# A change to a kernel

A Trainium2 kernel in Tile. Each change is traced through the code before it is run; then its result is given, and at the end why.

## The inputs

From the reference program:

~~~python
D_MODEL = 1024
BATCH = 1
SEQ = 256
DEPTH = 2
D_POOL = D_MODEL // 2
POOL_WINDOWS = (2, 4, 8, 16)
N_POOL_GROUPS = len(POOL_WINDOWS)
POOL_GROUP = D_POOL // N_POOL_GROUPS
D_ATTN = D_MODEL // 2
HEAD_DIM = 64
N_HEADS = D_ATTN // HEAD_DIM
DILATED_PATTERNS = ((128, 1), (512, 4), (2048, 16))
Q_BLOCK = 128
D_IN = D_POOL + 3 * D_ATTN
D_FF = 2816
N_EXPERTS = 8
TOP_K = 2
D_FF_EXPERT = 3584
EPS = 1e-6
N_DENSE = (DEPTH + 1) // 2
N_MOE = DEPTH // 2
kernel_name = "hybrid_pool_dilated_attn_moe_block"
_drawn_inputs = setup_inputs
def setup_inputs(seed: int = 0) -> dict:
    key = jax.random.key(seed)
    ks = jax.random.split(key, 20)
    f32 = jnp.float32
    nrm = lambda k, shape, fan_in: jax.random.normal(k, shape, f32) * (fan_in ** -0.5)
    gain = lambda k, shape: 1.0 + 0.05 * jax.random.normal(k, shape, f32)
    return {
        "x": jax.random.normal(ks[0], (BATCH, SEQ, D_MODEL), f32),
        "norm_mix": gain(ks[1], (DEPTH, D_MODEL)),
        "w_in": nrm(ks[2], (DEPTH, D_MODEL, D_IN), D_MODEL),
        "w_pool": nrm(ks[3], (DEPTH, N_POOL_GROUPS, POOL_GROUP, POOL_GROUP), POOL_GROUP),
        "pool_scale": gain(ks[4], (DEPTH, D_POOL)),
        "attn_gain": gain(ks[5], (DEPTH, D_ATTN)),
        "w_out": nrm(ks[6], (DEPTH, D_MODEL, D_MODEL), D_MODEL),
        "norm_ffn": gain(ks[7], (DEPTH, D_MODEL)),
        "ffn_wg": nrm(ks[8], (N_DENSE, D_MODEL, D_FF), D_MODEL),
        "ffn_wu": nrm(ks[9], (N_DENSE, D_MODEL, D_FF), D_MODEL),
        "ffn_wd": nrm(ks[10], (N_DENSE, D_FF, D_MODEL), D_FF),
        "w_router": nrm(ks[11], (N_MOE, D_MODEL, N_EXPERTS), D_MODEL),
        "moe_wg": nrm(ks[12], (N_MOE, N_EXPERTS, D_MODEL, D_FF_EXPERT), D_MODEL),
        "moe_wu": nrm(ks[13], (N_MOE, N_EXPERTS, D_MODEL, D_FF_EXPERT), D_MODEL),
        "moe_wd": nrm(ks[14], (N_MOE, N_EXPERTS, D_FF_EXPERT, D_MODEL), D_FF_EXPERT),
        "final_norm": gain(ks[15], (D_MODEL,)),
    }
def setup_inputs(seed=0):
    import zlib
    import numpy as np
    out = dict(_drawn_inputs(seed))
    spreads = {}
    factors = {}
    for name, (base, spread) in spreads.items():
        noise = np.random.default_rng([zlib.crc32(name.encode()), seed]).standard_normal(out[name].shape)
        drawn = base * np.exp(spread * noise) if base else spread * noise
        out[name] = __import__('jax').numpy.asarray(drawn.astype(out[name].dtype))
    for name, factor in factors.items():
        out[name] = (out[name] * factor).astype(out[name].dtype)
    return out
~~~

## The kernel

This version passes the check below. Parts that the changes do not touch are left out, as marked.

~~~python
from contextlib import ExitStack
import numpy as np
import concourse.bass as bass
import concourse.tile as tile
from concourse import mybir
from concourse.bass import ds
from concourse._compat import with_exitstack
F32 = mybir.dt.float32
F32R = mybir.dt.float32r
BF16 = mybir.dt.bfloat16
I32 = mybir.dt.int32
AF = mybir.ActivationFunctionType
ALU = mybir.AluOpType
EngineType = mybir.EngineType
AX = mybir.AxisListType
P = 128
SEQ = 256
NT = 2
D = 1024
NK = 8
DEPTH = 2
NH = 8
HD = 64
NG = 4
D_FF = 2816
NFU = D_FF // 256
NE = 8
D_FFE = 3584
NC_E = D_FFE // 512
EPS = 1e-6
NEG = -1e30
PIECE = 2048
VROW = NH * 65 + 64
PAD = 16
HALF = PIECE // 2
RAW_BUFS = 9
MORE_BUFS = 3
SPLIT_BUFS = 4
LOOKAHEAD = 2
NO = NE - 1
NN = 3
HP = P // 2
WIDE_AHEAD = 3
G_MIX = 0
G_FFN = 16
G_POOL = 32
G_ATTN = 40
G_END = 48
C_ID = 0
C_GAIN = 128
C_CT = C_GAIN + G_END
C_BIAS = C_CT + 384
C_INV = C_BIAS + 384
C_TRI = C_INV + 64
C_TIE = C_TRI + 128
C_FIN = C_CT
C_IOTA = C_FIN + D
C_END = C_IOTA + 128
@with_exitstack
def hybrid_kernel(ctx: ExitStack, tc: tile.TileContext, x_d, cst_d, fin_d, router_d,
                  wpool_d, win_d, wout_d, ffn_d, moe_d, out_d):
    nc = tc.nc
    const = ctx.enter_context(tc.tile_pool(name="const", bufs=1))
    ring = ctx.enter_context(tc.tile_pool(name="ring", bufs=RAW_BUFS))
    small = ctx.enter_context(tc.tile_pool(name="small", bufs=2))
    work = ctx.enter_context(tc.tile_pool(name="work", bufs=2))
    ps = ctx.enter_context(tc.tile_pool(name="ps", bufs=2, space=bass.MemoryType.PSUM))
    xs = const.tile([P, NT, D], F32, name="xs")
    cst = const.tile([P, C_END], F32, name="cst")
    router = const.tile([P, NK, NE], F32, name="router")
    nc.scalar.dma_start(cst[:, 0:C_CT], cst_d[:, 0:C_CT])
    nc.sync.dma_start(xs[:, 0, :], x_d[0:P, :])
    gains = cst[:, C_GAIN:C_GAIN + G_END]
    ident = cst[:, C_ID:C_ID + P]
    junk = const.tile([P, 512], BF16, name="junk")
    half = const.tile([P, 1], F32, name="half")
# ... lines 77 to 80 left out
    def nm(s):
        uid[0] += 1
        return f"{s}_{uid[0]}"
    def bank(tag, bufs):
        return ps.tile([P, 512], F32, tag=tag, name=nm("ps" + tag), bufs=bufs)
    def bank_a():
        return bank("A", 4)
    def bank_s():
        return bank("S", 2)
    def bank_t():
        return bank("T", 2)
    more = []
    turn = [0]
    def raw_tile():
        i = turn[0]
        turn[0] += 1
        if more and i % (RAW_BUFS + MORE_BUFS) >= RAW_BUFS:
            return more[0].tile([P, PIECE], F32, tag="more", name=nm("raw"), bufs=MORE_BUFS)
        return ring.tile([P, PIECE], F32, tag="raw", name=nm("raw"), bufs=RAW_BUFS)
    class Split:
        def __init__(self, src, whole=True, dmas=1):
            self.raw = raw_tile()
            n = PIECE // dmas
            for i in range(dmas):
                nc.sync.dma_start(self.raw[:, i * n:(i + 1) * n], src[..., i * n:(i + 1) * n])
            self.parts = [None, None]
            if whole:
                for i in range(2):
                    self.part(i)
        def part(self, i):
            hi = ring.tile([P, HALF], F32R, tag="hi", name=nm("hi"), bufs=SPLIT_BUFS)
            lo = ring.tile([P, HALF], F32R, tag="lo", name=nm("lo"), bufs=SPLIT_BUFS)
            v = self.raw[:, i * HALF:(i + 1) * HALF]
            nc.scalar.activation(hi, v, AF.Copy)
            nc.vector.tensor_tensor(lo, v, hi.bitcast(F32), op=ALU.subtract)
            self.parts[i] = (hi, lo)
        def at(self, c0, n):
            i, c = divmod(c0, HALF)
            return tuple(v[:, c:c + n] for v in self.parts[i])
    stage = Split
    def mm3(out, x, w, first, last, x_moves=False):
        for i, (a, b) in enumerate(((x[0], w[0]), (x[1], w[0]), (x[0], w[1]))):
            lhs, rhs = (b, a) if x_moves else (a, b)
            nc.tensor.matmul(out, lhs, rhs, start=first and i == 0, stop=last and i == 2)
    def sumsq(ss, i, src, n):
        nc.scalar.activation(junk, src, AF.Square, scale=n ** -0.5, accum_out=ss[:, i:i + 1])
    def rstd_to(out, ss, parts):
        mean = small.tile([P, 1], F32, tag="mean", name=nm("mean"), bufs=4)
        if parts == 2:
            nc.vector.tensor_scalar(mean, ss[:, 0:1], ss[:, 1:2], EPS, op0=ALU.add, op1=ALU.add)
        else:
            nc.vector.tensor_scalar(mean, ss[:, 0:1], EPS, None, op0=ALU.add)
        nc.gpsimd.tensor_tensor(out, mean, half, op=ALU.pow)
    def new_ss():
        return small.tile([P, 2], F32, tag="ss", name=nm("ss"), bufs=4)
    def split_evac(*parts):
        for hi, lo, src, g in parts:
            if g is None:
                nc.scalar.activation(hi, src, AF.Copy)
            else:
                nc.scalar.activation(hi, src, AF.Copy, scale=g)
        for hi, lo, src, g in parts:
            if g is None:
                nc.vector.tensor_tensor(lo, src, hi.bitcast(F32), op=ALU.subtract)
            else:
                nc.vector.scalar_tensor_tensor(lo, src, g, hi.bitcast(F32), op0=ALU.mult, op1=ALU.subtract)
    def gain(base, k):
        return gains[:, base + k:base + k + 1]
    def turned(src, nk, hi, lo, k0, t, gbase):
        for kb in range(0, nk, 4):
            pt = bank_t()
            for k in range(4):
                nc.tensor.transpose(pt[:, k * P:(k + 1) * P], src[:, (kb + k) * P:(kb + k + 1) * P], ident)
            for k in range(4):
                split_evac((hi[:, k0 + kb + k, t * P:(t + 1) * P], lo[:, k0 + kb + k, t * P:(t + 1) * P],
                            pt[:, k * P:(k + 1) * P], gain(gbase, kb + k)))
    class Norm:
        def __init__(self):
            self.r = small.tile([P, NT], F32, tag="r", name=nm("r"), bufs=2)
        def of(self, t):
            return self.r[:, t:t + 1]
        def add(self, t, acc, prev):
            for nb in range(2):
                v = xs[:, t, nb * 512:(nb + 1) * 512]
                if prev is None:
                    nc.vector.tensor_tensor(v, v, acc[nb, t], op=ALU.add)
                else:
                    nc.vector.scalar_tensor_tensor(v, acc[nb, t], prev.of(t), v, op0=ALU.mult, op1=ALU.add)
        def stats(self, t):
            ss = new_ss()
            for nb in range(2):
                sumsq(ss, nb, xs[:, t, nb * 512:(nb + 1) * 512], D)
            rstd_to(self.of(t), ss, 2)
        def spread(self, pool):
            bank = bank_t()
            one = pool.tile([P, P], F32, tag="one", name=nm("one"), bufs=1)
            nc.gpsimd.memset(one, 1.0)
            for t in range(NT):
                diag = pool.tile([P, P], F32, tag="diag", name=nm("diag"), bufs=2)
                nc.vector.tensor_scalar(diag, ident, self.of(t), None, op0=ALU.mult)
                nc.tensor.matmul(bank[:, t * P:(t + 1) * P], one, diag, start=True, stop=True)
            bc = pool.tile([P, SEQ], F32, tag="rbc", name=nm("rbc"), bufs=1)
            nc.vector.tensor_copy(bc, bank[:, 0:SEQ])
            return bc.unsqueeze(1).to_broadcast([P, 2, SEQ])
    def tok(hi, lo, k, t):
        return hi[:, k, t * P:(t + 1) * P], lo[:, k, t * P:(t + 1) * P]
    def hpair(pool):
        return (pool.tile([P, NK, SEQ], F32R, tag="hh", name=nm("hh"), bufs=2),
                pool.tile([P, NK, SEQ], F32R, tag="hl", name=nm("hl"), bufs=2))
    def mixer(l, pool, norm, hh, hl, early=None):
        wpool = pool.tile([P, NG, P], F32, tag="wpool", name=nm("wpool"), bufs=1)
        va = pool.tile([P, NT, VROW], F32, tag="va", name=nm("va"), bufs=1)
        nc.gpsimd.memset(va, 1.0)
        up = pool.tile([P, NG, PAD + SEQ], F32, tag="up", name=nm("up"), bufs=1)
        nc.gpsimd.memset(up[:, :, 0:PAD], 0.0)
        qT = pool.tile([P, 4, SEQ], F32, tag="qT", name=nm("qT"), bufs=1)
        kT = pool.tile([P, 4, SEQ], F32, tag="kT", name=nm("kT"), bufs=1)
        def proj_t(piece, evac):
            w = stage(win_d[l, piece])
            pb = bank_a()
            for cb in range(2):
                for k in range(NK):
                    mm3(pb[:, cb * 256:(cb + 1) * 256], (hh[:, k, :], hl[:, k, :]), w.at(k * 256 + cb * P, P),
                        k == 0, k == NK - 1, x_moves=True)
            evac(pb.rearrange("p (c t) -> p c t", c=2))
        def scores(h):
            r0 = (h % 2) * HD
            q = qT[r0:r0 + HD, h // 2, :]
            k = kT[r0:r0 + HD, h // 2, :]
            sb = bank_s()
            nc.tensor.matmul(sb[:, 0:384], identb, biasb, start=True, stop=False)
            nc.tensor.matmul(sb[:, 128:384], q[:, P:SEQ], k, start=False, stop=False)
            nc.tensor.matmul(sb[:, 0:128], q[:, 0:P], k[:, 0:P], start=False, stop=True)
            m = small.tile([P, 2], F32, tag="m", name=nm("m"), bufs=4)
            nc.vector.tensor_reduce(m[:, 0:1], sb[:, 0:128], axis=AX.X, op=ALU.max)
            nc.vector.tensor_reduce(m[:, 1:2], sb[:, 128:384], axis=AX.X, op=ALU.max)
            nm_ = small.tile([P, 2], F32, tag="nm", name=nm("nm"), bufs=4)
            nc.vector.tensor_tensor(nm_, m, negr, op=ALU.mult)
            p = pool.tile([P, 512], F32, tag="p", name=nm("p"), bufs=4)
            nc.scalar.activation(p[:, 0:128], sb[:, 0:128], AF.Exp, bias=nm_[:, 0:1], scale=norm.of(0))
            nc.scalar.activation(p[:, 128:384], sb[:, 128:384], AF.Exp, bias=nm_[:, 1:2], scale=norm.of(1))
            return p
        wv = early or [stage(win_d[l, i]) for i in range(2)]
        if l == 0:
            nc.sync.dma_start(cst[:, C_CT:C_END], cst_d[:, C_CT:C_END])
            nc.sync.dma_start(router, router_d)
        nc.sync.dma_start(wpool, wpool_d[l])
        for t in range(NT):
            vb = bank_a()
            for i in range(2):
                for k in range(4):
                    kk = 4 * i + k
                    mm3(vb, tok(hh, hl, kk, t), wv[i].at(k * 512, 512), kk == 0, kk == NK - 1)
            nc.scalar.activation(va[:, t, 0:NH * 65].rearrange("p (h c) -> p h c", c=65)[:, :, 0:HD],
                                 vb.rearrange("p (h c) -> p h c", c=HD), AF.Copy, scale=norm.of(t))
        identb = pool.tile([P, P], BF16, tag="identb", name=nm("identb"), bufs=1)
        nc.vector.tensor_copy(identb, ident)
        biasb = pool.tile([P, 384], BF16, tag="biasb", name=nm("biasb"), bufs=1)
        nc.vector.tensor_copy(biasb, cst[:, C_BIAS:C_BIAS + 384])
        negr = small.tile([P, NT], F32, tag="negr", name=nm("negr"), bufs=2)
        nc.vector.tensor_scalar(negr, norm.r, -1.0, None, op0=ALU.mult)
        rbc = norm.spread(pool)
        probs = []
        for hb in range(2):
            proj_t(2 + 2 * hb, lambda v: nc.scalar.activation(qT[:, 2 * hb:2 * hb + 2, :], v, AF.Copy, scale=HD ** -0.5))
            proj_t(3 + 2 * hb, lambda v: nc.vector.tensor_tensor(kT[:, 2 * hb:2 * hb + 2, :], v, rbc, op=ALU.mult))
            for h in range(4 * hb, 4 * hb + 4):
                probs.append(scores(h))
        y = [pool.tile([P, D], F32, tag="xn", name=nm("y"), bufs=2) for t in range(NT)]
        for h in range(NH):
            pt = bank_t()
            for j in range(3):
                src = probs[h][:, (0, 128, 256)[j]:(0, 128, 256)[j] + P]
                nc.tensor.transpose(pt[:, j * P:(j + 1) * P], src, ident)
            pm = pool.tile([P, 384], F32, tag="pm", name=nm("pm"), bufs=2)
            nc.vector.tensor_tensor(pm, pt[:, 0:384], cst[:, C_CT:C_CT + 384], op=ALU.mult)
            pv = bank_s()
            nc.tensor.matmul(pv[:, 0:P], pm[:, 0:P], va[:, 0, h * 65:h * 65 + P], start=True, stop=True)
            nc.tensor.matmul(pv[:, P:2 * P], pm[:, P:2 * P], va[:, 0, h * 65:h * 65 + P], start=True, stop=False)
            nc.tensor.matmul(pv[:, P:2 * P], pm[:, 2 * P:3 * P], va[:, 1, h * 65:h * 65 + P], start=False, stop=True)
            rd = small.tile([P, 2], F32, tag="rd", name=nm("rd"), bufs=4)
            pvt = pv[:, 0:2 * P].rearrange("p (t c) -> p t c", t=NT)
            nc.vector.reciprocal(rd, pvt[:, :, HD])
            for t in range(NT):
                nc.vector.tensor_scalar(y[t][:, 512 + h * HD:512 + (h + 1) * HD], pvt[:, t, 0:HD], rd[:, t:t + 1],
                                        None, op0=ALU.mult)
        yh, yl = hpair(pool)
        dT = up[:, :, PAD:]
        def y_part(k0, t, src, gbase):
            part = y[t][:, k0 * P:k0 * P + 512]
            ss = new_ss()
            sumsq(ss, 0, src, 512)
            r = small.tile([P, 1], F32, tag="ry", name=nm("ry"), bufs=4)
            rstd_to(r, ss, 1)
            nc.vector.tensor_scalar(part, src, r, None, op0=ALU.mult)
            turned(part, 4, yh, yl, k0, t, gbase)
        for g2 in range(2):
            gs = slice(2 * g2, 2 * g2 + 2)
            proj_t(6 + g2, lambda v: nc.vector.tensor_tensor(up[:, gs, PAD:], v, rbc, op=ALU.mult))
            cur = up[:, gs, :]
            for step in range(2 * g2 + 2):
                sh = 1 << step
                lo = 2 * sh - 1
                n = 1 if step == 2 * g2 + 1 else 2
                nxt = pool.tile([P, 2, PAD + SEQ], F32, tag=f"win{step % 2}", name=nm("win"), bufs=1)
                nc.vector.tensor_tensor(nxt[:, 2 - n:, lo:], cur[:, 2 - n:, lo:],
                                        cur[:, 2 - n:, lo - sh:PAD + SEQ - sh], op=ALU.add)
                cur = nxt
                if step < 2 * g2:
# ... lines 290 to 292 left out
                head = pool.tile([P, PAD], F32, tag="head", name=nm("head"), bufs=2)
                nc.vector.tensor_tensor(head, win[:, PAD:2 * PAD],
                                        cst[:, C_INV + g * PAD:C_INV + (g + 1) * PAD], op=ALU.mult)
                nc.vector.tensor_tensor(dT[:, g, 0:PAD], head, up[:, g, PAD:2 * PAD], op=ALU.subtract)
                nc.vector.scalar_tensor_tensor(dT[:, g, PAD:], win[:, 2 * PAD:], 1.0 / (2 * sh),
                                               up[:, g, 2 * PAD:], op0=ALU.mult, op1=ALU.subtract)
        for t in range(NT):
            y_part(4, t, y[t][:, 512:D], G_ATTN + l * 4)
        acc = {(nb, t): bank_a() for t in range(NT) for nb in range(2)}
        def out_proj(kh, nb, t, w):
            for k in range(4):
                kk = 4 * kh + k
                mm3(acc[nb, t], tok(yh, yl, kk, t), w.at(k * 512, 512), kk == 4, kk == 3)
        for t in range(NT):
            zb = bank_t()
            for g in range(NG):
                nc.tensor.matmul(zb[:, g * P:(g + 1) * P], dT[:, g, t * P:(t + 1) * P], wpool[:, g, :],
                                 start=True, stop=True)
            y_part(0, t, zb, G_POOL + l * 4)
        for nb in range(2):
# ... lines 313 to 317 left out
    def dense_ffn(l, i, pool, norm, hh, hl):
        acc = {(nb, t): bank_a() for t in range(NT) for nb in range(2)}
        def gated(a, ub):
            nc.vector.tensor_tensor(a, a, ub, op=ALU.mult)
            return a
        def a_tile(n):
            return work.tile([P, 512], F32, tag="a", name=nm("a"), bufs=2)[:, 0:n]
        def parted(a):
            ah = pool.tile([P, 512], F32R, tag="p", name=nm("ah"), bufs=4)
            al = pool.tile([P, 512], F32R, tag="p", name=nm("al"), bufs=4)
            split_evac((ah, al, a, None))
            return ah, al
        def first_unit():
            ws = [stage(ffn_d[i, 0, n]) for n in range(2)]
            tb = bank_t()
            for t in range(NT):
                gu = bank_s()
                for n in range(2):
                    for k in range(NK):
                        mm3(gu[:, n * 256:(n + 1) * 256], tok(hh, hl, k, t), ws[n].at(k * 256, 256),
                            k == 0, k == NK - 1)
                a = a_tile(256)
                nc.scalar.activation(a, gu[:, 0:256], AF.Silu, scale=norm.of(t))
                gated(a, gu[:, 256:512])
                for cb in range(2):
                    nc.tensor.transpose(tb[:, cb * 256 + t * P:cb * 256 + (t + 1) * P], a[:, cb * P:(cb + 1) * P],
                                        ident)
            return parted(tb)
        def up_unit(j):
            banks = []
            for n in range(2):
                w = stage(ffn_d[i, j, n])
                b = bank_s()
                for cb in range(2):
                    for k in range(NK):
                        mm3(b[:, cb * 256:(cb + 1) * 256], (hh[:, k, :], hl[:, k, :]), w.at(k * 256 + cb * P, P),
                            k == 0, k == NK - 1, x_moves=True)
                banks.append(b)
            a = a_tile(512)
            nc.vector.tensor_tensor(a.rearrange("p (c t) -> p c t", c=2), banks[0].rearrange("p (c t) -> p c t", c=2),
                                    rbc, op=ALU.mult)
            nc.scalar.activation(a, a, AF.Silu)
            return parted(gated(a, banks[1]))
        def down_part(j, parts, w, t):
            for kk in range(2):
                c = kk * 256 + t * P
                for nb in range(2):
                    mm3(acc[nb, t], (parts[0][:, c:c + P], parts[1][:, c:c + P]), w.at(kk * D + nb * 512, 512),
                        j == 0 and kk == 0, j == NFU - 1 and kk == 1)
        prev = first_unit()
        rbc = norm.spread(pool)
        for j in range(1, NFU):
            parts = up_unit(j)
# ... lines 371 to 378 left out
    def handover(pool, gbase, acc=None, close=None, prev=None):
        norm = Norm()
        hh, hl = hpair(pool)
        for t in range(NT):
            if close is not None:
                close(t)
                norm.add(t, acc, prev)
            turned(xs[:, t, :], NK, hh, hl, 0, t, gbase)
            norm.stats(t)
        return norm, hh, hl
    def moe(l, pool, acc, close):
        hnh = pool.tile([P, NT, D], F32R, tag="hnh", name="hnh", bufs=1)
        hnl = pool.tile([P, NT, D], F32R, tag="hnl", name="hnl", bufs=1)
        logits = pool.tile([P, NT, NE], F32, tag="logits", name="logits", bufs=1)
        sel = pool.tile([P, NT, NE], BF16, tag="sel", name="sel", bufs=1)
        tie = cst[:, C_TIE:C_TIE + 64].rearrange("p (e j) -> p e j", j=NE)
        norm = Norm()
        grouter = pool.tile([P, NK, NE], F32, tag="grouter", name="grouter", bufs=1)
        nc.vector.tensor_tensor(grouter, router, gains[:, G_FFN + l * NK:G_FFN + (l + 1) * NK].unsqueeze(2)
                                .to_broadcast([P, NK, NE]), op=ALU.mult)
        trib = pool.tile([P, P], BF16, tag="trib", name="trib", bufs=1)
        nc.gpsimd.tensor_copy(trib, cst[:, C_TRI:C_TRI + P])
        oneb = pool.tile([P, P], BF16, tag="oneb", name="oneb", bufs=1)
        nc.gpsimd.memset(oneb, 1.0)
        def route(t):
            xn = xs[:, t, :]
            lb = bank_s()
            for kb in range(0, NK, 4):
                pt = bank_t()
                for k in range(4):
                    nc.tensor.transpose(pt[:, k * P:(k + 1) * P], xn[:, (kb + k) * P:(kb + k + 1) * P], ident)
                hk = work.tile([P, 512], F32, tag="a", name=nm("hk"), bufs=2)
                if kb:
# ... lines 412 to 414 left out
                for k in range(4):
                    nc.tensor.matmul(lb[0:NE, 0:P], grouter[:, kb + k, :], hk[:, k * P:(k + 1) * P],
                                     start=kb + k == 0, stop=kb + k == NK - 1)
            norm.stats(t)
            lt = pool.tile([NE, P], F32, tag="lt", name=nm("lt"), bufs=2)
            nc.vector.tensor_copy(lt, lb[0:NE, 0:P])
            lb2 = bank_s()
            nc.tensor.transpose(lb2[:, 0:NE], lt, ident[0:NE, 0:NE])
            nc.vector.tensor_scalar(logits[:, t, :], lb2[:, 0:NE], norm.of(t), None, op0=ALU.mult)
            shape = [P, NE, NE]
            l_e = logits[:, t, :].unsqueeze(2).to_broadcast(shape)
            l_j = logits[:, t, :].unsqueeze(1).to_broadcast(shape)
            gt = pool.tile(shape, F32, tag="gt", name=nm("gt"), bufs=2)
            eq = pool.tile(shape, F32, tag="eq", name=nm("eq"), bufs=2)
            nc.vector.tensor_tensor(eq, l_j, l_e, op=ALU.is_equal)
            nc.vector.tensor_tensor(gt, l_j, l_e, op=ALU.is_gt)
            nc.vector.tensor_tensor(eq, eq, tie, op=ALU.mult)
            nc.vector.tensor_tensor(gt, gt, eq, op=ALU.add)
            rank = pool.tile([P, NE], F32, tag="rank", name=nm("rank"), bufs=2)
            nc.vector.tensor_reduce(rank, gt, axis=AX.X, op=ALU.add)
            nc.vector.tensor_scalar(sel[:, t, :], rank, 1.5, None, op0=ALU.is_lt)
            split_evac((hnh[:, t, :], hnl[:, t, :], xn, None))
        for t in range(NT):
            close(t)
            norm.add(t, acc, None)
            route(t)
        cb = bank_s()
        nc.tensor.matmul(cb[:, 0:8], trib, sel[:, 0, :], start=True, stop=True)
        nc.tensor.matmul(cb[:, 8:16], oneb, sel[:, 0, :], start=True, stop=False)
        nc.tensor.matmul(cb[:, 8:16], trib, sel[:, 1, :], start=False, stop=True)
        slot = pool.tile([P, NT, NE], F32, tag="slot", name="slot", bufs=1)
        nc.vector.tensor_tensor(slot, sel, cb[:, 0:16].rearrange("p (t e) -> p t e", e=NE), op=ALU.mult)
        class Group:
            def __init__(self, wide, narrow=None):
                self.wide, self.narrow = wide, narrow
                self.n = P if narrow is None else P + HP
                self.pm = pool.tile([P, NT, 2 * P], F32R, tag="pm", name=nm("pm"), bufs=2)
                self.rslot = pool.tile([P, 2], F32, tag="rslot", name=nm("rslot"), bufs=3)
                self.banks = {}
                wide.group, wide.col = self, 0
                wide.xg = [pool.tile([P, NK, P], F32R, tag=tag, name=nm(tag), bufs=2) for tag in ("xh", "xl")]
                if narrow is not None:
                    narrow.group, narrow.col = self, 1
                    narrow.xg = pool.tile([P, NK, HP], F32, tag="xs", name=nm("xn"), bufs=2)
            def mask(self, i):
                t, col = i % NT, i // NT
                if col == 0:
                    nc.vector.tensor_scalar(self.pm[:, t, 0:P], cst[:, C_IOTA:C_IOTA + P], self.wide.slot_col(t),
                                            None, op0=ALU.is_equal)
                elif self.narrow is not None:
                    nc.vector.tensor_scalar(self.pm[:, t, P:2 * P].rearrange("p (b s) -> p b s", b=2),
                                            cst[:, C_IOTA:C_IOTA + HP].unsqueeze(1).to_broadcast([P, 2, HP]),
                                            self.narrow.slot_col(t), None, op0=ALU.is_equal)
            def gather(self, j):
                bank = self.banks[j] = bank_t()
                for i in range(2):
                    k = 2 * j + i
                    n = 0
                    for part in (hnh, hnl):
                        for t in range(NT):
                            nc.tensor.matmul(bank[:, i * 256:i * 256 + self.n], part[:, t, k * P:(k + 1) * P],
                                             self.pm[:, t, 0:self.n], start=n == 0, stop=n == 3)
                            n += 1
            def evac(self, j):
                bank = self.banks.pop(j)
                parts = []
                for i in range(2):
                    k = 2 * j + i
                    g = gain(G_FFN + l * NK, k)
                    parts.append((self.wide.xg[0][:, k, :], self.wide.xg[1][:, k, :], bank[:, i * 256:i * 256 + P], g))
                    if self.narrow is not None:
                        nc.scalar.activation(self.narrow.xg[:, k, :], bank[:, i * 256 + P:i * 256 + P + HP], AF.Copy,
                                             scale=g)
                split_evac(*parts)
            def gather_scale(self):
                self.rb = bank_t()
                for col in range(1 if self.narrow is None else 2):
                    for t in range(NT):
                        nc.tensor.matmul(self.rb[:, col:col + 1], self.pm[:, t, col * P:(col + 1) * P].bitcast(F32),
                                         norm.of(t), start=t == 0, stop=t == NT - 1)
            def evac_scale(self):
                n = 1 if self.narrow is None else 2
                nc.vector.tensor_copy(self.rslot[:, 0:n], self.rb[:, 0:n])
        class Job:
            def __init__(self, src, slot_col, gate_col):
                self.src, self.slot_col, self.gate_col = src, slot_col, gate_col
                self.y = None
                self.banks = {}
            def scale(self):
                return self.group.rslot[:, self.col:self.col + 1]
            def turn_mask(self):
                self.tb = bank_t()
                for t in range(NT):
                    nc.tensor.transpose(self.tb[:, t * P:(t + 1) * P],
                                        self.group.pm[:, t, self.col * P:(self.col + 1) * P].bitcast(F32), ident)
            def evac_mask(self):
                self.pT = pool.tile([P, NT * P], F32R, tag=self.kind + "pT", name=nm("pT"), bufs=1)
                nc.scalar.activation(self.pT, self.tb[:, 0:NT * P], AF.Copy)
            def evac_y(self, nb):
                yh = pool.tile([P, 512], F32R, tag="ah", name=nm("yh"), bufs=2)
                yl = pool.tile([P, 512], F32R, tag="al", name=nm("yl"), bufs=2)
                split_evac((yh, yl, self.y[nb], None))
                self.yp[nb] = yh, yl
            def add(self, nb, t):
                xv = xs[:, t, nb * 512:(nb + 1) * 512]
                nc.vector.scalar_tensor_tensor(xv, self.banks.pop((nb, t)), self.gate_col(t), xv, op0=ALU.mult, op1=ALU.add)
# ... lines 521 to 523 left out
            def start(self):
                self.y = [bank_s() for nb in range(2)]
                self.yp = {}
            def evac(self, nb):
                self.evac_y(nb)
            def scatter(self, nb, t):
                b = self.banks[nb, t] = bank_s()
                for i in range(2):
                    nc.tensor.matmul(b, self.pT[:, t * P:(t + 1) * P], self.yp[nb][i], start=i == 0, stop=i == 1)
# ... lines 533 to 535 left out
            def start(self):
                self.y = [bank_a()]
                self.yp = {}
            def evac(self, nb):
                if nb == 0:
                    self.evac_y(0)
            def scatter(self, nb, t):
                b = self.banks[nb, t] = bank_a()
                rows = slice(nb * HP, (nb + 1) * HP)
                for i in range(2):
                    nc.tensor.matmul(b, self.pT[rows, t * P:(t + 1) * P], self.yp[0][i][rows, :], start=i == 0, stop=i == 1)
        class Chunk:
            def __init__(self, job, c):
                self.job, self.c = job, c
                self.n = 512 if job.splits else 256
            def silu(self):
                self.a = work.tile([P, 512], F32, tag="a", name=nm("a"), bufs=2)[:, 0:self.n]
                nc.scalar.activation(self.a, self.g[:, 0:self.n], AF.Silu, scale=self.job.scale())
            def gate_up(self):
                nc.vector.tensor_tensor(self.a, self.a, self.u[:, 0:self.n], op=ALU.mult)
            def turn(self):
                self.tb = bank_t()
                for j in range(self.n // P):
                    nc.tensor.transpose(self.tb[:, j * P:(j + 1) * P], self.a[:, j * P:(j + 1) * P], ident)
            def evac(self):
                if self.job.splits:
                    self.ah = pool.tile([P, 512], F32R, tag="ah", name=nm("ah"), bufs=2)
                    self.al = pool.tile([P, 512], F32R, tag="al", name=nm("al"), bufs=2)
                    split_evac((self.ah, self.al, self.tb, None))
                else:
                    self.aT = pool.tile([P, 256], F32, tag="aT", name=nm("aT"), bufs=1)
                    nc.vector.tensor_copy(self.aT, self.tb[:, 0:256])
# ... lines 568 to 596 left out
        def run(items, gathers):
# ... lines 598 to 607 left out
            def at(s, f, *a):
                before.setdefault(s, []).append((f, a))
            def then(s, f, *a):
                after.setdefault(s, []).append((f, a))
# ... lines 612 to 644 left out
            def fetch(s):
                kind, n, h = steps[s]
                if h % 2 == 0:
                    i = {"g": 0, "u": 2, "d": 4}[kind] + h // 2
                    pieces[s] = pieces[s + 1] = Split(chunks[n].job.src(chunks[n].c, i), whole=False)
                if chunks[n].job.splits:
                    pieces[s].part(h % 2)
            for s in range(LOOKAHEAD):
                fetch(s)
            for s in range(max(end, *before, *after) + 1):
                if s + LOOKAHEAD < end:
                    fetch(s + LOOKAHEAD)
# ... lines 657 to 674 left out
            for t in range(NT):
                for nb in range(2):
                    job.scatter(nb, t)
                    job.add(nb, t)
                final_stats(t)
        first = Wide(lambda c, i: moe_d[0, c, i], lambda t: slot[:, t, 0:1], lambda t: gate[:, t, 0:1])
# ... lines 681 to 689 left out
        for t in range(NT):
            nc.tensor.matmul(nb_[:, 0:NE], oneb, sel[:, t, :], start=t == 0, stop=t == NT - 1)
        counts = pool.tile([P, NE], F32, tag="counts", name="counts", bufs=1)
        nc.vector.tensor_copy(counts, nb_[:, 0:NE])
# ... lines 694 to 696 left out
        less = pool.tile(shape7, F32, tag="less", name="less", bufs=1)
        same = pool.tile(shape7, F32, tag="same", name="same", bufs=1)
        nc.vector.tensor_tensor(less, c_j, c_e, op=ALU.is_lt)
        nc.vector.tensor_tensor(same, c_j, c_e, op=ALU.is_equal)
        nc.vector.tensor_tensor(same, same, tie[:, 1:NE, 1:NE], op=ALU.mult)
        nc.vector.tensor_tensor(less, less, same, op=ALU.add)
        order = pool.tile([P, NO], F32, tag="order", name="order", bufs=1)
        nc.vector.tensor_reduce(order, less, axis=AX.X, op=ALU.add)
        iota0 = pool.tile([P, NO], F32, tag="iota0", name="iota0", bufs=1)
        nc.vector.tensor_scalar(iota0, cst[:, C_IOTA:C_IOTA + NO], -1.0, None, op0=ALU.add)
        place = pool.tile(shape7, F32, tag="place", name="place", bufs=1)
        nc.vector.tensor_tensor(place, order.unsqueeze(1).to_broadcast(shape7), iota0.unsqueeze(2).to_broadcast(shape7),
                                op=ALU.is_equal)
        def placed(out, v):
            tmp = pool.tile(shape7, F32, tag="placed", name=nm("placed"), bufs=2)
            nc.vector.tensor_tensor(tmp, place, v.unsqueeze(1).to_broadcast(shape7), op=ALU.mult)
            nc.vector.tensor_reduce(out, tmp, axis=AX.X, op=ALU.add)
        which = pool.tile([P, NO], F32, tag="which", name="which", bufs=1)
        placed(which, cst[:, C_IOTA:C_IOTA + NO])
        which_i = pool.tile([P, NO], I32, tag="which_i", name="which_i", bufs=1)
        nc.vector.tensor_copy(which_i, which)
        slot_o = pool.tile([P, NT, NO], F32, tag="slot_o", name="slot_o", bufs=1)
        for t in range(NT):
            placed(slot_o[:, t, :], slot[:, t, 1:NE])
        gate = pool.tile([P, NT, NE], F32, tag="gate", name="gate", bufs=1)
        mx = pool.tile([P, NT], F32, tag="mx", name="mx", bufs=1)
        nc.vector.tensor_reduce(mx, logits, axis=AX.X, op=ALU.max)
        dif = pool.tile([P, NT, NE], F32, tag="dif", name="dif", bufs=1)
        nc.vector.tensor_tensor(dif, logits, mx.unsqueeze(2).to_broadcast([P, NT, NE]), op=ALU.subtract)
        nc.scalar.activation(dif, dif, AF.Exp)
        nc.vector.tensor_tensor(dif, dif, sel, op=ALU.mult)
        den = pool.tile([P, NT], F32, tag="den", name="den", bufs=1)
        nc.vector.tensor_reduce(den, dif, axis=AX.X, op=ALU.add)
        rden = pool.tile([P, NT], F32, tag="rden", name="rden", bufs=1)
        nc.vector.reciprocal(rden, den)
        nc.vector.tensor_tensor(rden, rden, norm.r, op=ALU.mult)
        nc.vector.tensor_tensor(gate, dif, rden.unsqueeze(2).to_broadcast([P, NT, NE]), op=ALU.mult)
        gate_o = pool.tile([P, NT, NO], F32, tag="gate_o", name="gate_o", bufs=1)
        for t in range(NT):
            placed(gate_o[:, t, :], gate[:, t, 1:NE])
        room = pool.tile([P, NE], F32, tag="room", name="room", bufs=1)
        nc.vector.memset(room[:, 0:1], float(P))
        nc.vector.tensor_scalar(room[:, 1:NE], order, NN - 0.5, float(HP - P), op0=ALU.is_lt, op1=ALU.mult)
        nc.vector.tensor_scalar(room[:, 1:NE], room[:, 1:NE], float(P), None, op0=ALU.add)
        for t in range(NT):
            nc.vector.tensor_tensor(slot[:, t, 1:NE], slot[:, t, 1:NE], room[:, 1:NE], op=ALU.subtract)
        nc.vector.tensor_tensor(counts, counts, room, op=ALU.subtract)
        nc.vector.tensor_scalar(counts, counts, 0.0, None, op0=ALU.max)
        most = pool.tile([P, 1], F32, tag="most", name="most", bufs=1)
        nc.vector.tensor_reduce(most, counts, axis=AX.X, op=ALU.max)
        most_i = pool.tile([P, 1], I32, tag="most_i", name="most_i", bufs=1)
        nc.vector.tensor_copy(most_i, most)
        nc.gpsimd.dma_start(fin, fin_d.partition_broadcast(P))
        def ordered(kind, r):
            held = []
            def src(c, i):
                if not held:
                    held.append(nc.values_load(which_i[0:1, r:r + 1], engines=[EngineType.SP], min_val=1, max_val=NE - 1,
                                               skip_runtime_bounds_check_because="the place of one of seven experts"))
                return moe_d[ds(held[0], 1), c, i].rearrange("a p d -> p (a d)")
            return kind(src, lambda t: slot_o[:, t, r:r + 1], lambda t: gate_o[:, t, r:r + 1])
        narrow = [ordered(Narrow, r) for r in range(NN)]
        wide = [first] + [ordered(Wide, r) for r in range(NN, NO)]
# ... lines 760 to 762 left out
        rest = wc[WIDE_AHEAD:]
        for i, item in enumerate(sc):
            lo, hi = (len(rest) * j // (len(sc) - 1) for j in (i - 1, i)) if i else (0, 0)
            items += rest[lo:hi] + [item]
# ... lines 767 to 770 left out
        with tc.manual_schedule(engines={EngineType.PE, EngineType.DVE, EngineType.Activation}):
            run(items, gathers)
        n_most = nc.values_load(most_i[0:1, 0:1], min_val=0, max_val=SEQ,
                                skip_runtime_bounds_check_because="a count of the 256 tokens")
        with tc.If(n_most > 0):
            nc.vector.tensor_scalar(slot[:, :, 0], slot[:, :, 0], float(P), None, op0=ALU.subtract)
            with tc.For_i(0, NE) as e:
                cnt = small.tile([P, 1], I32, tag="cnt", name="cnt")
                nc.vector.tensor_copy(cnt, counts[:, ds(e, 1)])
                n_e = nc.values_load(cnt[0:1, 0:1], min_val=0, max_val=SEQ,
                                     skip_runtime_bounds_check_because="a count of the 256 tokens")
                with tc.If(n_e > 0):
                    sg_ = small.tile([P, 2, NT], F32, tag="slot_gate", name="slot_gate")
# ... lines 784 to 797 left out
            for t in range(NT):
                final_stats(t)
    fin = cst[:, C_FIN:C_FIN + D]
    rfin = const.tile([P, NT], F32, name="rfin")
    def final_stats(t):
        ss = new_ss()
        for nb in range(2):
            sumsq(ss, nb, xs[:, t, nb * 512:(nb + 1) * 512], D)
        rstd_to(rfin[:, t:t + 1], ss, 2)
    with tc.tile_pool(name="dense", bufs=2) as pool:
        early = [stage(win_d[0, 0], dmas=2)]
        nc.sync.dma_start(xs[:, 1, :], x_d[P:SEQ, :])
        early.append(stage(win_d[0, 1], dmas=2))
        norm, *h = handover(pool, G_MIX)
        acc, close = mixer(0, pool, norm, *h, early)
        norm, *h = handover(pool, G_FFN, acc, close)
        acc, close = dense_ffn(0, 0, pool, norm, *h)
        norm, *h = handover(pool, G_MIX + NK, acc, close, norm)
        acc, close = mixer(1, pool, norm, *h)
    with tc.tile_pool(name="moe", bufs=2, reuse_waits="tile") as pool, \
            tc.tile_pool(name="more", bufs=MORE_BUFS, reuse_waits="tile") as extra:
        more.append(extra)
        moe(1, pool, acc, close)
    with tc.tile_pool(name="fin", bufs=4) as pool:
        for t in range(NT):
            for nb in range(2):
                cols = slice(nb * 512, (nb + 1) * 512)
                o = pool.tile([P, 512], F32, tag="o", name=nm("o"))
                nc.vector.scalar_tensor_tensor(o, xs[:, t, cols], rfin[:, t:t + 1], fin[:, cols],
                                               op0=ALU.mult, op1=ALU.mult)
                nc.sync.dma_start(out_d[t * P:(t + 1) * P, cols], o)
def _constants():
    c = np.zeros((P, C_END), np.float32)
    i = np.arange(P)
    c[:, C_ID:C_ID + P] = np.eye(P)
    def mult(q, k):
        d = q - k
        n = (d <= 128).astype(np.int64) + (d % 4 == 0) + (d % 16 == 0)
        return np.where(d >= 0, n, 0)
    for j, (q0, k0) in enumerate(((0, 0), (P, 0), (P, P))):
        m = mult(q0 + i[:, None], k0 + i[None, :])
        c[:, C_CT + j * P:C_CT + (j + 1) * P] = m.T
        c[:, C_BIAS + j * P:C_BIAS + (j + 1) * P] = np.where(m > 0, 0.0, NEG)
    c[:, C_IOTA:C_IOTA + P] = i + 1
    c[:, C_TRI:C_TRI + P] = i[:, None] <= i[None, :]
    e = np.arange(NE)
    c[:, C_TIE:C_TIE + 64] = (e[None, :] < e[:, None]).reshape(-1)
    for g in range(NG):
        c[:, C_INV + g * PAD:C_INV + (g + 1) * PAD] = 1.0 / np.minimum(np.arange(PAD) + 1, 2 << g)
    return c
def _by_k(w, k0, nk, c0, ncol):
    return w[k0 * P:(k0 + nk) * P, c0:c0 + ncol].reshape(nk, P, ncol).transpose(1, 0, 2).reshape(P, nk * ncol)
def _layout(a):
    f = {n: np.asarray(v) for n, v in a.items()}
    cols = lambda v: v.reshape(-1, P).T
    win = np.empty((DEPTH, 8, P, PIECE), np.float32)
    wout = np.empty((DEPTH, 4, P, PIECE), np.float32)
    for l in range(DEPTH):
        w = f["w_in"][l]
        for n, c0 in ((2, 512), (3, 1024), (4, 768), (5, 1280), (6, 0), (7, 256)):
            win[l, n] = _by_k(w, 0, NK, c0, 256)
        for i in range(2):
            win[l, i] = _by_k(w, 4 * i, 4, 1536, 512)
        for kh in range(2):
            for nb in range(2):
                wout[l, 2 * kh + nb] = _by_k(f["w_out"][l], 4 * kh, 4, nb * 512, 512)
    nd = f["ffn_wg"].shape[0]
    ffn = np.empty((nd, NFU, 3, P, PIECE), np.float32)
    for i in range(nd):
        for j in range(NFU):
            ffn[i, j, 0] = _by_k(f["ffn_wg"][i], 0, NK, j * 256, 256)
            ffn[i, j, 1] = _by_k(f["ffn_wu"][i], 0, NK, j * 256, 256)
            ffn[i, j, 2] = _by_k(f["ffn_wd"][i], 2 * j, 2, 0, D)
    moe = np.empty((NE, NC_E, 6, P, PIECE), np.float32)
    for n, key in enumerate(("moe_wg", "moe_wu")):
        w = f[key][0].reshape(NE, 2, 4, P, NC_E, 512)
        moe[:, :, 2 * n:2 * n + 2] = w.transpose(0, 4, 1, 3, 2, 5).reshape(NE, NC_E, 2, P, PIECE)
    w = f["moe_wd"][0].reshape(NE, NC_E, 2, 2, P, D)
    moe[:, :, 4:6] = w.transpose(0, 1, 2, 4, 3, 5).reshape(NE, NC_E, 2, P, PIECE)
    cst = _constants()
    cst[:, C_GAIN:C_GAIN + G_END] = np.concatenate(
        [cols(f[n]) for n in ("norm_mix", "norm_ffn", "pool_scale", "attn_gain")], axis=1)
    return {
        "x": f["x"].reshape(SEQ, D),
        "cst": cst,
        "fin": f["final_norm"],
        "router": f["w_router"][0].reshape(NK, P, NE).transpose(1, 0, 2),
# ... lines 885 to 890 left out
def kernel(**inputs):
    import concourse.bacc as bacc
    from concourse.bass_utils import run_bass_kernel_spmd
    nc = bacc.Bacc("TRN2", target_bir_lowering=False, num_devices=1)
    arrays, args = {}, []
    for name, v in _layout(inputs).items():
        v = np.ascontiguousarray(v)
        arrays[f"in_{name}"] = v
        args.append(nc.dram_tensor(f"in_{name}", v.shape, mybir.dt.from_np(v.dtype), kind="ExternalInput").ap())
    args.append(nc.dram_tensor("out", (SEQ, D), F32, kind="ExternalOutput").ap())
    with tile.TileContext(nc) as tc:
        hybrid_kernel(tc, *args)
    r = run_bass_kernel_spmd(nc, [arrays], core_ids=[0])
    return r.results[0]["out"].reshape(1, SEQ, D)
~~~

## The check

Each version is built for the chip and then run in the instruction-level simulator with its race detector on. The run must end, and the outputs must be finite and agree with the reference within bounds. A version can fail by a data race, a semaphore race, a deadlock, NaN or inf, wrong values, a read of memory that it has not written, or a refusal by the build. The simulator fills memory that was never written with NaN and refuses most reads of bytes that still belong to an earlier tile. Tile gives a tile its slot at its first write; tiles of one tag take their slots in the order in which the code first writes them, while other ready work may be reordered; a deadlock over slots is found when the kernel is built.

## Change 1, to the kernel above

~~~diff
--- before.py
+++ after.py
@@ -203,23 +203,25 @@
                     mm3(pb[:, cb * 256:(cb + 1) * 256], (hh[:, k, :], hl[:, k, :]), w.at(k * 256 + cb * P, P),
                         k == 0, k == NK - 1, x_moves=True)
             evac(pb.rearrange("p (c t) -> p c t", c=2))
-        def scores(h):
-            r0 = (h % 2) * HD
-            q = qT[r0:r0 + HD, h // 2, :]
-            k = kT[r0:r0 + HD, h // 2, :]
-            sb = bank_s()
-            nc.tensor.matmul(sb[:, 0:384], identb, biasb, start=True, stop=False)
-            nc.tensor.matmul(sb[:, 128:384], q[:, P:SEQ], k, start=False, stop=False)
-            nc.tensor.matmul(sb[:, 0:128], q[:, 0:P], k[:, 0:P], start=False, stop=True)
-            m = small.tile([P, 2], F32, tag="m", name=nm("m"), bufs=4)
-            nc.vector.tensor_reduce(m[:, 0:1], sb[:, 0:128], axis=AX.X, op=ALU.max)
-            nc.vector.tensor_reduce(m[:, 1:2], sb[:, 128:384], axis=AX.X, op=ALU.max)
-            nm_ = small.tile([P, 2], F32, tag="nm", name=nm("nm"), bufs=4)
-            nc.vector.tensor_tensor(nm_, m, negr, op=ALU.mult)
-            p = pool.tile([P, 512], F32, tag="p", name=nm("p"), bufs=4)
-            nc.scalar.activation(p[:, 0:128], sb[:, 0:128], AF.Exp, bias=nm_[:, 0:1], scale=norm.of(0))
-            nc.scalar.activation(p[:, 128:384], sb[:, 128:384], AF.Exp, bias=nm_[:, 1:2], scale=norm.of(1))
-            return p
+        def scores(h0):
+            banks = [bank_s() for i in range(2)]
+            for q0, k1 in ((P, SEQ), (0, P)):
+                for i in range(2):
+                    q, k = (v[i * HD:(i + 1) * HD, h0 // 2, :] for v in (qT, kT))
+                    nc.tensor.matmul(banks[i][:, P - q0:P - q0 + k1], q[:, q0:q0 + P], k[:, 0:k1], start=True, stop=True)
+            for i in range(2):
+                sb = banks[i]
+                s = pool.tile([P, 384], F32, tag="s", name=nm("s"), bufs=2)
+                m = small.tile([P, 2], F32, tag="m", name=nm("m"), bufs=4)
+                for j, c in enumerate((slice(0, 256), slice(256, 384))):
+                    nc.vector.tensor_tensor_reduce(s[:, c], sb[:, c], cst[:, C_BIAS:C_BIAS + 384][:, c], 1.0, NEG,
+                                                   ALU.add, ALU.max, m[:, j:j + 1])
+                nm_ = small.tile([P, 2], F32, tag="nm", name=nm("nm"), bufs=4)
+                nc.vector.tensor_tensor(nm_, m, negr, op=ALU.mult)
+                p = pool.tile([P, 512], F32, tag="p", name=nm("p"), bufs=4)
+                nc.scalar.activation(p[:, 0:256], s[:, 0:256], AF.Exp, bias=nm_[:, 0:1], scale=norm.of(1))
+                nc.scalar.activation(p[:, 256:384], s[:, 256:384], AF.Exp, bias=nm_[:, 1:2], scale=norm.of(0))
+                probs.append(p)
         wv = early or [stage(win_d[l, i]) for i in range(2)]
         if l == 0:
             nc.sync.dma_start(cst[:, C_CT:C_END], cst_d[:, C_CT:C_END])
@@ -233,24 +235,21 @@
                     mm3(vb, tok(hh, hl, kk, t), wv[i].at(k * 512, 512), kk == 0, kk == NK - 1)
             nc.scalar.activation(va[:, t, 0:NH * 65].rearrange("p (h c) -> p h c", c=65)[:, :, 0:HD],
                                  vb.rearrange("p (h c) -> p h c", c=HD), AF.Copy, scale=norm.of(t))
-        identb = pool.tile([P, P], BF16, tag="identb", name=nm("identb"), bufs=1)
-        nc.vector.tensor_copy(identb, ident)
-        biasb = pool.tile([P, 384], BF16, tag="biasb", name=nm("biasb"), bufs=1)
-        nc.vector.tensor_copy(biasb, cst[:, C_BIAS:C_BIAS + 384])
         negr = small.tile([P, NT], F32, tag="negr", name=nm("negr"), bufs=2)
-        nc.vector.tensor_scalar(negr, norm.r, -1.0, None, op0=ALU.mult)
+        for t in range(NT):
+            nc.vector.tensor_scalar(negr[:, 1 - t:2 - t], norm.of(t), -1.0, None, op0=ALU.mult)
         rbc = norm.spread(pool)
         probs = []
         for hb in range(2):
             proj_t(2 + 2 * hb, lambda v: nc.scalar.activation(qT[:, 2 * hb:2 * hb + 2, :], v, AF.Copy, scale=HD ** -0.5))
             proj_t(3 + 2 * hb, lambda v: nc.vector.tensor_tensor(kT[:, 2 * hb:2 * hb + 2, :], v, rbc, op=ALU.mult))
-            for h in range(4 * hb, 4 * hb + 4):
-                probs.append(scores(h))
+            for h in range(4 * hb, 4 * hb + 4, 2):
+                scores(h)
         y = [pool.tile([P, D], F32, tag="xn", name=nm("y"), bufs=2) for t in range(NT)]
         for h in range(NH):
             pt = bank_t()
             for j in range(3):
-                src = probs[h][:, (0, 128, 256)[j]:(0, 128, 256)[j] + P]
+                src = probs[h][:, (256, 0, 128)[j]:(256, 0, 128)[j] + P]
                 nc.tensor.transpose(pt[:, j * P:(j + 1) * P], src, ident)
             pm = pool.tile([P, 384], F32, tag="pm", name=nm("pm"), bufs=2)
             nc.vector.tensor_tensor(pm, pt[:, 0:384], cst[:, C_CT:C_CT + 384], op=ALU.mult)
@@ -835,9 +834,10 @@
         n = (d <= 128).astype(np.int64) + (d % 4 == 0) + (d % 16 == 0)
         return np.where(d >= 0, n, 0)
     for j, (q0, k0) in enumerate(((0, 0), (P, 0), (P, P))):
+        b = C_BIAS + (256, 0, 128)[j]
         m = mult(q0 + i[:, None], k0 + i[None, :])
         c[:, C_CT + j * P:C_CT + (j + 1) * P] = m.T
-        c[:, C_BIAS + j * P:C_BIAS + (j + 1) * P] = np.where(m > 0, 0.0, NEG)
+        c[:, b:b + P] = np.where(m > 0, 0.0, NEG)
     c[:, C_IOTA:C_IOTA + P] = i + 1
     c[:, C_TRI:C_TRI + P] = i[:, None] <= i[None, :]
     e = np.arange(NE)
~~~

### Trace

1. Hunks in order.
   - Hunk 1 replaces `scores(h)` with `scores(h0)`. It touches two "S" banks per head pair, two plain matmuls per bank, a new SBUF tag "s" (`[P, 384]`, bufs=2), `tensor_tensor_reduce` on the vector engine, tags "m", "nm" and "p", and the column order of `p`.
   - Hunk 2a removes `identb` and `biasb`.
   - Hunk 2b fills `negr` by column, swapped.
   - Hunk 2c calls `scores` on h = 0, 2 and 4, 6.
   - Hunk 2d changes the `probs` offsets to (256, 0, 128).
   - Hunk 3 places the bias blocks at `C_BIAS + (256, 0, 128)[j]`.

2. Intended layout. The readers set it.
   - `slice(0, 256)` is scaled by `norm.of(1)`, so it is query block 1 against keys 0..255.
   - `slice(256, 384)` is scaled by `norm.of(0)`, so it is query block 0 against keys 0..127.
   - In `_constants`, j=0 (q 0, k 0) goes to offset 256, j=1 (q 128, k 0) to 0, and j=2 (q 128, k 128) to 128. That agrees.
   - The transposes take j=0 from 256, j=1 from 0 and j=2 from 128, which matches the three `C_CT` blocks in their old order. Readers and table are consistent.

3. `negr`. `negr[:, 1 - t:2 - t]` for t=0 is column 1 = -r(0); for t=1 it is column 0 = -r(1). `m` column 0 is query block 1 and column 1 is query block 0. The product `m * negr` therefore pairs correctly with `scale=norm.of(1)` and `scale=norm.of(0)`. Both columns are written before the full read. This closes.

4. Do the matmuls fill the layout of step 2? The line is `nc.tensor.matmul(banks[i][:, P - q0:P - q0 + k1], q[:, q0:q0 + P], k[:, 0:k1], start=True, stop=True)`, run over `((P, SEQ), (0, P))`.
   - First trip: q0=128, k1=256. The output starts at 128-128=0 and ends at 256, so it covers columns 0:256. Queries are 128..255 and keys 0..255. This is as intended.
   - Second trip: q0=0, k1=128. The output starts at 128-0=128 and ends at 128+128=256, so it covers columns 128:256. Queries are 0..127 and keys 0..127.
   - The readers expect the second product at 256:384. It lands instead on the second half of the first product, with `start=True`, so it overwrites there.
   - For i=0 and i=1 the columns are the same; only the bank and the 64 contraction rows differ.

5. What then stands in columns 256:384? The only writers of `banks[i]` are those two matmuls, and their union is 0:256. The old opening matmul, `sb[:, 0:384], identb, biasb`, covered all 384 columns and has been removed. Nothing else names the bank between `bank_s()` and the reads.

6. Who reads them? With j=1, `c = slice(256, 384)`: `nc.vector.tensor_tensor_reduce(s[:, c], sb[:, c], ...)` reads `sb[:, 256:384]`. Could an earlier use of the physical bank have left finite data there?
   - In layer 0, the printed work before this point uses "T" in `turned` and `norm.spread`, and "A" in the v projection and `proj_t`.
   - The first `bank_s()` calls in program order are those of `scores(0)`. The "T" and "A" tags have their own slots; 4+2+2 banks make up the eight.
   - So on the first pair, columns 256:384 of both "S" banks have not been written by any printed instruction. Even a later reuse would only find another tile's leftovers.
   - The Trainium skill's PSUM page says `first_mm` clears bits over the bank but not data, and that unwritten bytes keep old contents. The `start=True` flags therefore supply no zeros in 256:384.

7. Does the value matter? `s[:, 256:384]` feeds `m[:, 1:2]`, then `nm_`, then `p[:, 256:384]`, then `pm[:, 0:128]` and the output of all tokens 0..127. With a NaN fill it would spread. Independently, `s[:, 128:256]` would hold query block 0's scores under block 1's bias, so wrong values would also follow. Both come after the read itself.

8. Remaining places: matmul flags and operand rows.
   - The row ranges `v[i * HD:(i + 1) * HD, h0 // 2, :]` start at 0 and 64 for both operands, so they match.
   - The output uses all 128 partitions and at most 256 columns of one bank.
   - The two heads of a pair use different row tiles but also different banks, so the row-tile collision does not arise between them.
   - Each group is a single matmul, so clearing the bits breaks no accumulation.

9. Vector operands. `tensor_tensor_reduce` has one PSUM input (`sb`) and one SBUF input (`cst`), which respects the limit of one PSUM tensor input. The initial NEG with max is harmless, and -1e30 plus a score stays finite. The bias slice is loaded by the layer 0 DMA of `cst[:, C_CT:C_END]`, issued earlier in `mixer`; Tile orders that dependency. No further fault shows here.

10. Slots.
    - "S": each pair writes two banks, and the next pair waits for the reductions to read them.
    - "p" has 4 buffers for 8 heads. p4..p7 need the transposes of heads 0..3. These use "T" twice, with pm0 and pm1 freeing pt0 and pt1, so pt2 and pt3 can be written.
    - pv0's "S" bank comes after pair 6,7, whose exponentials need only p0..p3 released. No cycle appears.
    - "s" is freed after its two exponentials.

11. Space for the dense pool. Removed: 256 + 768 = 1024 bytes. Added: 2 × 1536 = 3072. Net growth: 2048.
    - Outside this pool: constants about 14848, ring 73728 + 32768 = 106496, small about 1024, work 4096; together 126464.
    - Dense tags: hh/hl 32768, wpool 2048, va 4672, up 4352, qT and kT 8192, p 8192, xn 8192, pm 3072, windows 4352, head 128, one/diag/rbc 2560, s 3072; together 81600.
    - The sum is 208064 against about 208 KiB (about 212,800), leaving about 4,700 bytes. Omitted lines could add tags, so this is not exact, but the printed total fits.

12. Leftovers. `identb` and `biasb` have no printed reader left. `probs` is filled by `scores` through the closure, created before the first call, in the order h0, h0+1. The reads of `p` stay inside 0:384. These close.

13. Weighing. The offset `P - q0` places the second block at 128:256 on every trip and every schedule. The first fault met is the layer 0, head 0 reduction over `sb[:, 256:384]`, bytes that no instruction wrote. NaN from the fill and the overwritten scores of query block 1 rank behind it: the first is a consequence downstream, the second an independent effect of the same offset. The forecast is a stop on a read of unwritten PSUM.

Verdict before the run: it reads memory that it has not written, or goes out of bounds (chance of passing: 2 in 100).

### Result

The version read memory that it had not written, or went out of bounds.

~~~text
RuntimeError: Attempt to read data for psum tensor psS_47_370 (id: 10) accessed memory that's uninitialized
~~~

## Trying a fix

Steps 4 to 6 found this: `psS_47_370` is an "S" bank from `bank_s()`, read at columns 256:384 that no matmul wrote. The output offset `P - q0` must become 0 for q0=128 and 256 for q0=0. Readers, bias table and transposes already agree, so only the writer changes.

~~~diff
--- before.py
+++ after.py
@@ -209,5 +209,6 @@
                 for i in range(2):
                     q, k = (v[i * HD:(i + 1) * HD, h0 // 2, :] for v in (qT, kT))
-                    nc.tensor.matmul(banks[i][:, P - q0:P - q0 + k1], q[:, q0:q0 + P], k[:, 0:k1], start=True, stop=True)
+                    c0 = 2 * (P - q0)
+                    nc.tensor.matmul(banks[i][:, c0:c0 + k1], q[:, q0:q0 + P], k[:, 0:k1], start=True, stop=True)
             for i in range(2):
                 sb = banks[i]
~~~

`c0` is 0 and then 256, so the products fill 0:256 and 256:384 without overlap, the exact ranges that the reductions read. The second `start=True` clears bits but keeps data, and no later matmul adds to the first block. Bank use and tile sizes are unchanged. A hidden fault could still lie in the semantics of `tensor_tensor_reduce` or in the space total, which rests on left-out lines; both look sound, so a pass is expected. Chance of passing: 92 in 100.

The patched version passed the check.

The run confirms that products at 0:256 and 256:384 satisfy the reductions and give values within bounds; the patched version was not run on a chip. The patch cures the fault: it ends both the unwritten read and the overwrite of 128:256, by offsets alone. It adds no ordering and gives up no part of the change. The single try touched one printed matmul, and no other printed place needs mending. The change's other hunks were not tested alone.

## Why change 1 failed

The rule is the simulator's: every PSUM byte that a vector reduction like this one reads must have been written, and must not still belong to an earlier tile. Before the change, the opening matmul into `sb[:, 0:384]` protected these lines, since it wrote all 384 columns whatever the later products covered.

A chip would compute wrong values too (not run). The PSUM page says bytes a matmul does not write keep old data, so query block 0's softmax would use leftovers.

The trace in hindsight. Step 4 decided it, by evaluating the slice for both trips; steps 5 and 6 carried it to the reduction that reads the missing columns. The 11th step's sums recount to 126464, 81600 and 208064, with about 4,700 left.

The patched version keeps the swapped `negr`, the bias order, the "s" tag and the `probs` offsets unchanged, so its pass bears out in the simulator what steps 2, 3, 9, 10 and 11 concluded. Step 11 rested partly on left-out lines, and said so. The overwrite of 128:256, the second fault named in steps 4 and 7, is absent from the patched version.

To carry over. When a full-width opening matmul is removed or the column blocks of a PSUM tile are reordered, evaluate each remaining output slice with numbers. Check that their union covers every column read, and that no `start=True` product lands on columns of another product that are still to be read.
